# A change to a kernel

A Trainium2 kernel in raw Bass. Each change is traced through the code before it is run; then its result is given, and at the end why.

## The inputs

From the reference program:

~~~python
D_MODEL = 1024
BATCH = 1
SEQ = 512
DEPTH = 2
GLA_HEADS = 4
GLA_DK = 64
GLA_DV = 128
GLA_GATE_RANK = 16
GLA_GATE_TAU = 16.0
GLA_CHUNK = 64
ATT_HEADS = 8
ATT_HD = 64
DILATED_BRANCHES = ((128, 1), (512, 4), (2048, 16))
GLA_QK_W = GLA_HEADS * GLA_DK
GLA_V_W = GLA_HEADS * GLA_DV
ATT_W = ATT_HEADS * ATT_HD
AB_IN_W = 2 * GLA_QK_W + 2 * GLA_V_W + GLA_GATE_RANK + 3 * ATT_W
AB_OUT_W = GLA_V_W + ATT_W
D_RNN = 1024
RNN_BLOCKS = 8
RNN_BLOCK_W = D_RNN // RNN_BLOCKS
CONV_W = 4
LRU_C = 8.0
PEER_HEADS = 8
PEER_NKEYS = 128
PEER_EXPERTS = PEER_NKEYS * PEER_NKEYS
PEER_DQ = 256
PEER_TOPK = 16
PEER_BLOCK = 128
NORM_EPS = 1e-6
N_EVEN = (DEPTH + 1) // 2
N_ODD = DEPTH // 2
kernel_name = "hybrid_gla_dilated_rglru_peer"
_drawn_inputs = setup_inputs
def setup_inputs(seed: int = 0) -> dict:
    key = jax.random.key(seed)
    ks = jax.random.split(key, 24)
    nrm = jax.random.normal
    D = D_MODEL
    lru_u = jax.random.uniform(ks[14], (N_ODD, D_RNN), minval=0.9, maxval=0.999)
    lru_a = lru_u ** (1.0 / LRU_C)
    return {
        "x": nrm(ks[0], (BATCH, SEQ, D), jnp.float32),
        "mix_norm": 1.0 + 0.02 * nrm(ks[1], (DEPTH, D)),
        "ffn_norm": 1.0 + 0.02 * nrm(ks[2], (DEPTH, D)),
        "ab_w_in": nrm(ks[3], (N_EVEN, D, AB_IN_W)) * D ** -0.5,
        "gla_w_alpha": nrm(ks[4], (N_EVEN, GLA_GATE_RANK, GLA_QK_W)) * GLA_GATE_RANK ** -0.5,
        "gla_b_alpha": 0.1 * nrm(ks[5], (N_EVEN, GLA_QK_W)),
        "gla_head_gain": 1.0 + 0.02 * nrm(ks[6], (N_EVEN, GLA_V_W)),
        "ab_w_out": nrm(ks[7], (N_EVEN, AB_OUT_W, D)) * AB_OUT_W ** -0.5,
        "c_w_in": nrm(ks[8], (N_ODD, D, 2 * D_RNN)) * D ** -0.5,
        "c_conv_w": nrm(ks[9], (N_ODD, CONV_W, D_RNN)) * CONV_W ** -0.5,
        "c_conv_b": 0.02 * nrm(ks[10], (N_ODD, D_RNN)),
        "c_w_rgate": nrm(ks[11], (N_ODD, RNN_BLOCKS, RNN_BLOCK_W, RNN_BLOCK_W)) * RNN_BLOCK_W ** -0.5,
        "c_b_rgate": 0.02 * nrm(ks[12], (N_ODD, D_RNN)),
        "c_w_igate": nrm(ks[13], (N_ODD, RNN_BLOCKS, RNN_BLOCK_W, RNN_BLOCK_W)) * RNN_BLOCK_W ** -0.5,
        "c_b_igate": 0.02 * nrm(ks[15], (N_ODD, D_RNN)),
        "c_lambda": jnp.log(lru_a) - jnp.log1p(-lru_a),
        "c_w_out": nrm(ks[16], (N_ODD, D_RNN, D)) * D_RNN ** -0.5,
        "peer_w_query": nrm(ks[17], (DEPTH, D, PEER_HEADS * PEER_DQ)) * D ** -0.5,
        "peer_sub_keys": nrm(ks[18], (DEPTH, PEER_HEADS, 2, PEER_NKEYS, PEER_DQ // 2)) * (PEER_DQ // 2) ** -0.5,
        "peer_u": nrm(ks[19], (DEPTH, PEER_EXPERTS, D)) * D ** -0.5,
        "peer_v": nrm(ks[20], (DEPTH, PEER_EXPERTS, D)) * (PEER_HEADS * PEER_TOPK) ** -0.5,
        "final_norm": 1.0 + 0.02 * nrm(ks[21], (D,)),
    }
def setup_inputs(seed=0):
    import zlib
    import numpy as np
    out = dict(_drawn_inputs(seed))
    spreads = {}
    factors = {'ffn_norm': 6.536,
     'gla_b_alpha': 2.842,
     'gla_head_gain': 5.704,
     'c_b_rgate': 64.0,
     'c_b_igate': 39.407,
     'final_norm': 7.54}
    for name, (base, spread) in spreads.items():
        noise = np.random.default_rng([zlib.crc32(name.encode()), seed]).standard_normal(out[name].shape)
        drawn = base * np.exp(spread * noise) if base else spread * noise
        out[name] = __import__('jax').numpy.asarray(drawn.astype(out[name].dtype))
    for name, factor in factors.items():
        out[name] = (out[name] * factor).astype(out[name].dtype)
    return out
~~~

## The kernel

This version passes the check below. Parts that the changes do not touch are left out, as marked.

~~~python
import math
from contextlib import ExitStack
import numpy as np
import concourse.bass as bass
from concourse import mybir
F32 = mybir.dt.float32
I32 = mybir.dt.int32
U32 = mybir.dt.uint32
ALU = mybir.AluOpType
ACT = mybir.ActivationFunctionType
AX = mybir.AxisListType
P = 128
D = 1024
KD = D // P
T = 512
NT = T // P
EPS = 1e-6
BC = 256
GH, GDK, GDV, GRANK, GCHUNK = 4, 64, 128, 16, 64
GPAIRS = GH * GDK // P
GV_W = GH * GDV
# ... lines 22 to 27 left out
PH, PK, NKEYS = 8, 16, 128
HK = PH * PK
# ... lines 30 to 33 left out
NEG = -3.0e38
# ... lines 35 to 48 left out
    def sb(self, name, shape, dt=F32):
        return self.stack.enter_context(self.nc.sbuf_tensor(f"{self.name}_{name}", shape, dt))
    def at(self, name, place, shape, dt=F32):
# ... lines 52 to 54 left out
    def sem(self, name):
        return self.nc.alloc_semaphore(f"{self.name}_{name}")
# ... lines 57 to 59 left out
BUFS = 7
DIAGS = 3
HALF = T // 2
# ... lines 63 to 66 left out
    def part(self, name, first, shape, dt=F32):
        assert first + math.prod(shape[1:]) <= self.words, (name, first, shape)
        return self.s.at(name, self.base + first * 4, shape, dt)
    def sb(self, name, shape, dt=F32):
        first = self.next
        self.next = first + -(-math.prod(shape[1:]) // 8) * 8
        return self.part(name, first, shape, dt)
class Choice:
    PAIRS = PH // 2
    def __init__(self, nc, s, consts, scores, room):
        self.nc, self.iota, self.scores = nc, consts["iota"], scores
        self.work = room.sb("work", [P, 2, NKEYS])
        self.cv, self.ci = (room.sb(f"cand_{x}", [P, 2, NCAND]) for x in ("sum", "id"))
        self.at = room.sb("cand_at", [P, NCAND])
        at_pick = room.next
        self.pick = [room.sb(f"pick{k}", [P, PK, NCAND]) for k in range(2)]
        self.topf = room.part("topf", at_pick, [P, 4, PK])
        self.spare = room.part("cand_left", at_pick + PK * NCAND, [P, 2, NCAND])
        self.top = room.sb("top", [P, 2 * PH, PK])
        self.topi = room.sb("topi", [P, 2 * PH, PK], U32)
        self.best = room.sb("best", [P, PH, PK])
        self.posi = room.sb("posi", [P, 2, PK], U32)
        self.posf = room.sb("posf", [P, 2, PK])
        self.idf = room.sb("idf", [P, 2 * PK])
        self.idi = room.sb("idi", [P, 2, HK], I32)
        self.gate = room.sb("gate", [P, 2, HK])
# ... lines 93 to 100 stand in the diff
        dve.wait_ge(self.chain, self.links)
        self.nc.vector.memset(self.tick[:], 0.0)
    def best_of(self, dve, lists):
        nc, low, high = self.nc, slice(0, 8), slice(8, 16)
        for values, _, best, _ in lists:
            last = nc.vector.max(best[:, low], values)
        self.link(dve, last)
        for values, copy, best, _ in lists:
            last = nc.vector.match_replace(copy, best[:, low], values, NEG)
        for values, copy, best, at in lists:
            last = nc.vector.max_index(at[:, low], best[:, low], values)
        self.link(dve, last)
        for _, copy, best, _ in lists:
            last = nc.vector.max(best[:, high], copy)
        self.link(dve, last)
        for _, copy, best, at in lists:
            last = nc.vector.max_index(at[:, high], best[:, high], copy)
        self.link(dve, last)
    def positions(self):
# ... lines 120 to 159 stand in the diff
    def exponentials(self, act, p, g):
        act.wait_ge(self.diff, p * self.PAIRS + g + 1)
        heads = self.best[:, 2 * g:2 * g + 2]
        self.nc.scalar.activation(heads, heads, ACT.Exp).then_inc(self.exped, 1)
    def gates(self, dve, p, g):
        nc, heads = self.nc, slice(2 * g, 2 * g + 2)
        dve.wait_ge(self.exped, p * self.PAIRS + g + 1)
# ... lines 167 to 184 left out
class Experts:
    def __init__(self, nc, s, choice, A, consts, bank, resid, scale, gain_rows, ring, room):
        self.nc, self.choice, self.ident, self.ps, self.resid, self.scale = nc, choice, consts["ident"], bank, resid, scale
        self.uv, self.gain, self.ring = (A["uv0"], A["uv1"]), gain_rows, ring
        self.bufs = len(ring)
        self.hid = room.sb("hid", [P, HK])
        self.act_out = room.sb("act_out", [P, HK])
# ... lines 192 to 204 stand in the diff
                nc.gpsimd.indirect_dma_start(self.ring[n % self.bufs], None, self.uv[p // NT],
                                             bass.IndirectOffsetOnAxis(self.choice.idi[:, p % 2, k:k + 1], 0)).then_inc(
                                                 self.landed[n % self.bufs], 16)
    def row_inputs(self, dve, p):
        c = p % NT
        dve.wait_ge(self.gain_in, 16 if p < NT else 48)
        if p:
            dve.wait_ge(self.dotted, p * HK)
        self.nc.vector.scalar_tensor_tensor(self.ps[:, 6:8], self.resid[:, c].rearrange("p (a d) -> p a d", a=2), self.scale(p),
                                            self.gain[p // NT].rearrange("p (a d) -> p a d", a=2), ALU.mult, ALU.mult).then_inc(self.x_there, 1)
        dve.wait_ge(self.x_there, p + 1)
    def dot(self, dve, p, k):
# ... lines 217 to 219 left out
        self.nc.vector.tensor_tensor_reduce(out=row, in0=row, in1=self.ps[:, 6:8], scale=1.0, scalar=0.0, op0=ALU.mult, op1=ALU.add,
                                            accum_out=self.hid[:, k:k + 1]).then_inc(self.dotted, 1)
# ... lines 222 to 224 left out
    def place(self, dve, p, k):
        n = p * HK + k
        dve.wait_ge(self.gelued, n + 1)
        if k % (2 * PK) == 0:
            dve.wait_ge(self.choice.gated, p * self.choice.PAIRS + k // (2 * PK) + 1)
        if n >= DIAGS:
            dve.wait_ge(self.v_done, n - DIAGS + 1)
        self.nc.vector.tensor_scalar(self.diagonal[:, n % DIAGS], self.ident[:], self.act_out[:, k:k + 1],
                                     self.choice.gate[:, p % 2, k:k + 1], ALU.mult, ALU.mult).then_inc(self.placed, 1)
    def add(self, dve, p):
        dve.wait_ge(self.v_done, (p + 1) * HK)
# ... lines 236 to 241 stand in the diff
            pe.wait_ge(self.added, p)
        pe.wait_ge(self.placed, n + 1)
        wide = T if k == 0 else BC
        for a in range(D // wide):
# ... lines 246 to 251 stand in the diff
        self.nc, self.bufs, self.ps = nc, bufs, bank
        self.count = len(bufs)
        self.used, self.taken = s.sem("w_used"), s.sem("w_taken")
        self.loaded = [s.sem(f"w_loaded{k}") for k in range(self.count)]
    def load(self, sp, b, src):
        if b >= self.count:
            sp.wait_ge(self.used, b - self.count + 1)
        sp.dma_start(self.bufs[b % self.count], src).then_inc(self.loaded[b % self.count], 16)
    PIECES = 2 * KD
    def product(self, pe, b, xT, by_row, pieces=range(PIECES)):
        nc = self.nc
        w = self.bufs[b % self.count].rearrange("p (k c) -> p k c", k=KD)
        for n in pieces:
            a, d = divmod(n, KD)
            out, cols = self.ps[:, b % 2, a * HALF:(a + 1) * HALF], slice(a * P, (a + 1) * P)
# ... lines 267 to 280 left out
        self.nc, self.resid, self.gains, self.ident, self.ps = nc, resid, gains, ident, bank
        self.ss, self.ms, self.root, self.rs = (s.sb(f"n_{x}", [P, 8, 2]) for x in ("ss", "ms", "root", "rs"))
        self.squared, self.mean, self.rooted, self.scaled, self.normed, self.turned, self.x_there = (
            s.sem(f"n_{x}") for x in ("squared", "mean", "rooted", "scaled", "normed", "turned", "x_there"))
# ... lines 285 to 302 left out
    def mean_dve(self, dve, n):
        dve.wait_ge(self.squared, 2 * n + 2)
        self.nc.vector.tensor_scalar(self.ms[:, n], self.ss[:, n], 1.0 / D, EPS, ALU.mult, ALU.add).then_inc(self.mean, 1)
# ... lines 306 to 324 left out
class Tail:
    def __init__(self, nc, s, A, layer, out_blocks, firsts, weights, norms, bank, resid, scores, keys, q, rows, xT, choice):
        self.nc, self.layer, self.firsts, self.w, self.norms, self.ps, self.resid = nc, layer, firsts, weights, norms, bank, resid
        self.out_blocks, self.query_blocks, self.keys_dram = out_blocks, A["w_query"][layer], A["keysT"][layer]
        self.scores, self.keys, self.q, self.rows, self.xT, self.choice = scores, keys, q, rows, xT, choice
# ... lines 330 to 352 left out
    def act_scores(self, act, hf, i):
        m = hf * PH + i
        act.wait_ge(self.s_done, m + 1)
        if i == 0 and self.layer:
            act.wait_ge(self.choice.chosen, (2 * hf + 2) * self.choice.PAIRS)
        if i == 0:
            act.wait_ge(self.norms.scaled, self.n(hf) + 1)
        for t in range(2):
            last = self.nc.scalar.activation(self.scores[:, 2 * hf + t, 2 * i:2 * i + 2].rearrange("p o c -> p (o c)"),
                                             self.ps[:, 2 + m % 2, t * 2 * NKEYS:(t + 1) * 2 * NKEYS], ACT.Copy,
                                             scale=self.norms.rs[:, self.n(hf), t:t + 1])
        last.then_inc(self.s_taken, 1)
# ... lines 365 to 377 left out
    def pe_turn(self, pe, hf, i):
        pe.wait_ge(self.w.taken, self.firsts[hf] + i + 1)
        self.norms.turn_sums(pe, self.n(hf), i)
    def pe_query(self, pe, hf, i):
        if i == 0:
            pe.wait_ge(self.norms.x_there, KD * (self.n(hf) + 1))
# ... lines 384 to 395 stand in the diff
        pe.wait_ge(self.w.taken, self.firsts[hf] + 4 + i + 1)
        if m == 0:
# ... lines 398 to 406 left out
class First:
# ... lines 408 to 411 left out
    A_BANK, KV_BANK, O_BANK = ((2, 3), (2, 3)), ((5, 6), (2, 3)), ((4, 7), (2, 3))
    BIASES = (0, 0, 0, 2, 3, 4, 6, 7, 8, 8, 8, 8)
    def __init__(self, nc, s, A, weights, norms, bank, resid, ident, place, own, rows):
        self.nc, self.A, self.w, self.norms, self.ps, self.resid, self.ident = nc, A, weights, norms, bank, resid, ident
        self.mixed = rows, own("mixed", 0, [P, 2, D])[0]
# ... lines 417 to 419 left out
        self.gg = place("gla_gate", 4096, [P, 2, GV_W])
# ... lines 421 to 429 left out
        self.head_gain = place("head_gain", 15872, [P, GV_W])
        self.w_rank = place("w_rank", 16384, [P, KD, GRANK])
        self.b_alpha = place("b_alpha", 16512, [P, GPAIRS])
        M = GPAIRS
# ... lines 434 to 440 stand in the diff
        self.mixT = own("mixT", 0, [P, KD, HALF])
        self.ss, self.root = s.sb("gla_ss", [P, 2, GH]), s.sb("gla_root", [P, 2, GH])
        self.mx, self.nb, self.den, self.rden = (s.sb(f"att_{x}", [P, 2 * 2 * AH]) for x in ("mx", "nb", "den", "rden"))
        names = ("consts ranked glr z_done zb absd ed lnd scand expd ended eke_d ke_there k_turned rows_there dec_there a_done masked kv_done "
# ... lines 445 to 454 left out
    def link(self, dve, ins):
        self.links += 1
        ins.then_inc(self.chain, 1)
        dve.wait_ge(self.chain, self.links)
    def sp_constants(self, sp):
        A = self.A
        for dst, src in ((self.scan_mask[:], A["scan_mask"].partition_broadcast(P)), (self.causal[:], A["causal"]), (self.w_alpha[:], A["w_alpha"]),
                         (self.head_gain[:], A["head_gain"].partition_broadcast(P)), (self.w_rank[:], A["w_glr"]), (self.b_alpha[:], A["b_alpha"])):
# ... lines 463 to 465 left out
    def until(self, g, kind):
        return self.FIRST[g] + (kind - 6 * g) % self.IN + 1
# ... lines 468 to 524 left out
    def gla_out_pe(self, pe, g, t):
        if t == 0:
            pe.wait_ge(self.states, g + 1)
        pe.wait_ge(self.masked, 2 * g + t + 1)
        if t:
            pe.wait_ge(self.o_taken, 2 * g + t)
        for h in range(GH):
            m, hh = h // 2, h % 2
            r, cols, o = slice(GDK * hh, GDK * hh + GDK), slice(m * GDV, (m + 1) * GDV), self.O_BANK[g][hh]
            last = self.nc.tensor.matmul(self.ps[:, o, cols], self.att[:, t, h], self.gv[:, t, h * GDV:(h + 1) * GDV], start=True, stop=False)
            for c in (2 * t, 2 * t + 1):
                half = GCHUNK * (c % 2)
                last = self.nc.tensor.matmul(self.ps[half:half + GCHUNK, o, cols], self.qd[g][r, m, c * GCHUNK:(c + 1) * GCHUNK],
                                             self.state[r, m, c], start=False, stop=True)
        last.then_inc(self.o_done, 1)
# ... lines 540 to 547 left out
    def att_pe(self, pe, g, u):
# ... lines 549 to 569 left out
        if u >= 2:
# ... lines 571 to 576 left out
                                        self.av[:, k, h * AHD:(h + 1) * AHD], start=k == 0, stop=k == t)
# ... lines 578 to 585 stand in the diff
            if d % 2 == 1:
                last.then_inc(self.m_turned, 1)
    def out_wait_pe(self, pe, g):
        pe.wait_ge(self.m_there, 4 * (g + 1))
    def in_act(self, act, g, i):
# ... lines 591 to 593 left out
        heads, cols = slice(2 * (kind // 3), 2 * (kind // 3) + 2), slice((kind % 2) * HALF, (kind % 2 + 1) * HALF)
        dst = (self.aq[:, heads] if kind in (0, 3) else self.ak[:, heads, g * HALF:(g + 1) * HALF] if kind in (1, 4) else
# ... lines 596 to 609 left out
    def gla_decays_act(self, act, g):
        nc = self.nc
        act.wait_ge(self.scand, GPAIRS * (g + 1))
        nc.scalar.activation(self.e[g][:], self.b[g][:], ACT.Exp, scale=1.0 / GATE_TAU).then_inc(self.expd, 1)
        nc.scalar.activation(self.ln[g][:], self.b[g][:], ACT.Exp, scale=-1.0 / GATE_TAU).then_inc(self.expd, 1)
        act.wait_ge(self.ended, g + 1)
        nc.scalar.activation(self.zt[g][:], self.zt[g][:], ACT.Exp, scale=1.0 / GATE_TAU).then_inc(self.eke_d, 1)
    def gla_rows_act(self, act, g):
# ... lines 618 to 627 stand in the diff
        lo = self.O_BANK[g]
        for a in range(2):
            ins = self.nc.scalar.activation(o[:, a], self.ps[:, lo[a], 0:GPAIRS * GDV].rearrange("p (m v) -> p m v", v=GDV), ACT.Copy)
        ins.then_inc(self.o_taken, 1)
    def gla_root_act(self, act, g):
        act.wait_ge(self.ssd, g + 1)
        self.nc.scalar.activation(self.root[:], self.ss[:], ACT.Sqrt).then_inc(self.rooted, 1)
    def att_exp_act(self, act, g, u):
# ... lines 636 to 641 left out
        nc.scalar.activation(self.pr[:, x % 2, 0:w], self.sc[:, x % 2, 0:w], ACT.Exp, bias=self.nb[:, x:x + 1], scale=float(AHD) ** -0.5,
                             accum_out=self.den[:, x:x + 1]).then_inc(self.prob, 1)
    def att_keep_act(self, act, g, u):
# ... lines 645 to 648 left out
        if u >= 2:
# ... lines 650 to 657 stand in the diff
        self.nc.vector.memset(self.att[:], 0.0)
        self.nc.vector.memset(self.state[:, :, 0], 0.0)
# ... lines 660 to 691 left out
    def gla_states_dve(self, dve, g):
# ... lines 693 to 695 left out
        for c in range(chunks):
            for m in range(GPAIRS):
                at = m * HALF + c // 2 * GDV
                new, end = self.ps[:, self.KV_BANK[g][c % 2], at:at + GDV], (c + 1) * GCHUNK - 1
                last = nc.vector.scalar_tensor_tensor(self.state[:, m, c + 1], self.state[:, m, c], self.e[g][:, m, end:end + 1], new,
                                                      ALU.mult, ALU.add)
# ... lines 702 to 729 stand in the diff
            h, tl, t, x = self.unit(g, u)
# ... lines 731 to 735 left out
            nc.vector.tensor_tensor_reduce(out=self.sc[:, x % 2, 0:w], in0=self.raw(g, x, t), in1=self.bias[:, h % 2, T - w:T],
                                           scale=1.0, scalar=NEG, op0=ALU.add, op1=ALU.max,
                                           accum_out=self.mx[:, x:x + 1]).then_inc(self.biased, 1)
# ... lines 739 to 749 left out
class Recurrent:
# ... lines 751 to 753 left out
        self.nc, self.A, self.w, self.norms, self.tail, self.ps, self.xT, self.xb, self.gb, self.xc = nc, A, weights, norms, tail, bank, xT, xb, gb, xc
        self.ig, self.av, self.rg, self.rows, self.wr, self.wi, self.experts = ig, av, gb, rows, wr, wi, experts
# ... lines 756 to 765 left out
    def link(self, dve, ins):
        self.links += 1
        ins.then_inc(self.chain, 1)
        dve.wait_ge(self.chain, self.links)
    def sp_constants(self, sp):
        A = self.A
        for dst, src in ((self.wr[:], A["w_rgate"]), (self.wi[:], A["w_igate"]), (self.cw[:], A["conv_w"]),
                         (self.vec[:, 0], A["conv_b"]), (self.vec[:, 1], A["b_rgate"]), (self.vec[:, 2], A["b_igate"]),
                         (self.vec[:, 3], A["lam"])):
# ... lines 775 to 828 left out
        last = CONV - 1
# ... lines 830 to 908 left out
    def gates_pe(self, pe, hf, g):
# ... lines 910 to 912 left out
        if g >= 2:
            pe.wait_ge(self.gated, hf * RT + g - 1)
        elif g == 0:
            pe.wait_ge(self.norms.x_there, KD * (5 + 2 * hf))
        nc.tensor.matmul(self.ps[:, 2 + g % 2, 0:HALF], self.wr[:, g], self.xc[:, g], start=True, stop=True)
        nc.tensor.matmul(self.ps[:, 2 + g % 2, HALF:], self.wi[:, g], self.xc[:, g], start=True, stop=True).then_inc(self.g_done, 1)
class Final:
    def __init__(self, nc, s, resid, out, rows, gain, experts):
# ... lines 921 to 933 stand in the diff
    def root_act(self, act, c):
        act.wait_ge(self.mean, c + 1)
        self.nc.scalar.activation(self.root[:, c:c + 1], self.ms[:, c:c + 1], ACT.Sqrt).then_inc(self.rooted, 1)
    def mean_dve(self, dve, c):
        dve.wait_ge(self.squared, c + 1)
        self.nc.vector.tensor_scalar(self.ms[:, c:c + 1], self.ss[:, c:c + 1], 1.0 / D, EPS, ALU.mult, ALU.add).then_inc(self.mean, 1)
    def dve(self, dve, c):
        nc = self.nc
        dve.wait_ge(self.rooted, c + 1)
        nc.vector.reciprocal(self.rs[:, c:c + 1], self.root[:, c:c + 1]).then_inc(self.scaled, 1)
        dve.wait_ge(self.scaled, c + 1)
        nc.vector.scalar_tensor_tensor(self.rows[:, c], self.resid[:, c], self.rs[:, c:c + 1], self.gain, ALU.mult,
                                       ALU.mult).then_inc(self.there, 1)
# ... lines 947 to 962 left out
def trunk(nc, A, out):
    with Scope(nc, "main") as s:
        resid = s.sb("resid", [P, NT, D])
# ... lines 966 to 974 left out
        own = lambda name, at, shape: [part(f"{name}{k}", 4096 * k + at, shape) for k in range(2)]
        room.next = 8192 + 16520
        wbuf = room.sb("w_block", [P, 2, KD * BC])
        choice = Choice(nc, s, consts, scores, room)
        gain0 = room.sb("gain0", [P, D])
        weights = Weights(nc, s, [wbuf[:, k] for k in range(2)], bank)
        norms = Norms(nc, s, resid, gains, ident, bank)
        ring = room.sb("ring", [P, BUFS, 2 * D])
        mix0 = First(nc, s, A, weights, norms, bank, resid, ident, place, own, ring[:, 0].rearrange("p (t d) -> p t d", t=2))
        keys = place("keys", 12800, [P, 2 * PH * NKEYS])
        tail0 = Tail(nc, s, A, 0, A["w_out0"], (12, 36), weights, norms, bank, resid, scores, keys, place("q0", 4096, [P, 2, 2, HALF]),
# ... lines 986 to 993 left out
        scale = lambda p: norms.rs[:, p // 2 * 2 + 1, p % 2:p % 2 + 1]
        experts = Experts(nc, s, choice, A, consts, bank, resid, scale, gain_rows, [ring[:, k] for k in range(BUFS)], room)
        mix1 = Recurrent(nc, s, A, weights, norms, tail1, bank, xT, xb, own("gate_x", 0, [P, RT, HALF]), xc, own("i_gate", 2048, [P, RT, HALF]),
# ... lines 997 to 1008 stand in the diff
                mix0.sp_in(sp, 0, i)
            mix0.sp_constants(sp)
            sp.dma_start(resid[:, 2:4], x[:, 2:4]).then_inc(loaded[1], 16)
            sp.dma_start(iota[:], A["iota"].partition_broadcast(P)).then_inc(loaded[1], 16)
            tail0.sp_keys(sp)
            sp.dma_start(gain_rows[0], A["ffn_rows"][0].partition_broadcast(P)).then_inc(experts.gain_in, 16)
            for g in range(2):
                heads = 0
# ... lines 1017 to 1039 left out
            final.sp(sp)
        @block.gpsimd
        def _(pool):
# ... lines 1043 to 1053 stand in the diff
                    mix0.in_act(act, 0, n // weights.PIECES)
                if n == 33:
                    mix0.rank_act(act, 0)
                if n == 41:
                    mix0.gla_logs_act(act, 0)
                if n == 52:
# ... lines 1060 to 1073 stand in the diff
            tail0.act_squares(act, 0)
            norms.root_mean(act, 1)
            act.wait_ge(loaded[1], 32)
            for t in range(2):
                norms.squares(act, 2, mix0.rows[1], t)
            norms.root_mean(act, 2)
# ... lines 1080 to 1089 stand in the diff
                for k in range(HK):
                    experts.activate(act, p, k)
# ... lines 1092 to 1094 left out
                    if p == 0:
# ... lines 1096 to 1109 left out
                        if k == 70:
                            mix0.gla_rows_act(act, 1)
# ... lines 1112 to 1118 stand in the diff
                        if p * HK + k == ends(0, IN_AT, i) + 3:
                            mix0.in_act(act, 1, i)
# ... lines 1121 to 1128 left out
                    if p in tails:
                        tail, half = tails[p]
# ... lines 1131 to 1166 left out
                    if p == 2 * NT - 1:
                        if k in (10, 20, 30):
# ... lines 1169 to 1178 stand in the diff
            dve.wait_ge(mix0.consts, mix0.CONSTS)
            mix0.gla_z_dve(dve, 0)
            mix0.gla_scan_dve(dve, 0)
            for u in range(2 * AH + 2):
                mix0.att_dve(dve, 0, u)
                if u == 13:
                    mix0.gla_keys_dve(dve, 0)
# ... lines 1186 to 1195 stand in the diff
                norms.mean_dve(dve, n)
                norms.scale_dve(dve, n)
# ... lines 1198 to 1211 stand in the diff
                if p:
                    experts.row_inputs(dve, p)
                for k in range(HK):
# ... lines 1215 to 1221 left out
                    for q, at in sights(p, k):
                        for i in range(PH):
                            if at == HEAD_AT[q][i]:
                                if q % 2:
                                    choice.head(dve, q % NT, i)
                                else:
                                    tail, half = tails[q - 1]
                                    tail.rank_dve(dve, half, i)
# ... lines 1230 to 1236 stand in the diff
                        if k in (13, 29, 45):
                            choice.greatest(dve, k // 16 + 1)
# ... lines 1239 to 1254 left out
                        if k == 74:
                            mix0.gla_states_dve(dve, 1)
# ... lines 1257 to 1267 stand in the diff
                            mix0.att_dve(dve, 1, u)
                    if p in tails:
                        tail, half = tails[p]
# ... lines 1271 to 1296 left out
                    if p == 2 * NT - 1:
                        if k in (12, 22, 32):
                            final.mean_dve(dve, k // 10 - 1)
# ... lines 1300 to 1311 stand in the diff
                if n == 31:
                    mix0.rank_pe(pe, 0)
# ... lines 1314 to 1319 left out
                    mix0.gla_turn_pe(pe, 0)
                if n == 148:
# ... lines 1322 to 1329 stand in the diff
                tail0.pe_out(pe, 0, i, mix0.mixT[0])
# ... lines 1331 to 1338 stand in the diff
            for p in range(2 * NT):
                hf = 0 if p < NT else 1
                for k in range(HK):
                    experts.sum_rows(pe, p, k)
                    if p == 0:
                        if k == 0:
                            pe.wait_ge(norms.x_there, KD * 3)
# ... lines 1346 to 1397 left out
def kernel(**inputs):
# ... lines 1399 to 1411 left out
    wide = range(0, D, BC)
# ... lines 1413 to 1454 left out
    for name, a in arrays.items():
        feed[f"in_{name}"] = np.ascontiguousarray(a)
        A[name] = nc.dram_tensor(f"in_{name}", a.shape, mybir.dt.from_np(a.dtype), kind="ExternalInput").ap()
# ... lines 1458 to 1461 left out
~~~

## The check

Each version is built for the chip and then run in the instruction-level simulator with its race detector on. The run must end, and the outputs must be finite and agree with the reference within bounds. A version can fail by a data race, a semaphore race, a deadlock, NaN or inf, wrong values, a read of memory that it has not written, or a refusal by the build. The simulator fills memory that was never written with NaN and refuses most reads of bytes that still belong to an earlier tile. The race detector takes semaphore waits and drains, with what follows from them, as order. Queue order serves between TensorE's matmuls and transposes, except in the row-tile case below; on another engine it does not order a compute instruction's write after an earlier compute instruction's read, whatever the distance. It also counts as data races, when nothing orders them, two engines on one PSUM bank and 32-partition quadrant, reads included; two matmuls from different row tiles of one tiling mode into one bank and quadrant; and two Pool instructions in which different Q7 cores both read or both write the same 16 partitions, the cores being counted from each operand's start partition. A wait on an engine's compute instruction covers its earlier compute instructions. Most reads of SBUF or PSUM bytes last written under another tensor's name are refused, padding included.

## Change 1, to the kernel above

~~~diff
--- before.py
+++ after.py
@@ -93,8 +93,8 @@
         self.den = room.sb("den", [P, PH])
         self.tick = room.sb("tick", [P, 1])
         self.links = 0
-        self.chain, self.diff, self.exped, self.chosen, self.gated = (
-            s.sem(f"choice_{x}") for x in ("chain", "diff", "exped", "chosen", "gated"))
+        self.chain, self.diff, self.exped, self.first, self.chosen, self.gated = (
+            s.sem(f"choice_{x}") for x in ("chain", "diff", "exped", "first", "chosen", "gated"))
     def link(self, dve, ins):
         self.links += 1
         ins.then_inc(self.chain, 1)
@@ -120,40 +120,46 @@
         self.nc.vector.tensor_copy(self.at[:], self.iota[:, 0:NCAND])
     def head(self, dve, c, i):
         self.best_of(dve, [(self.scores[:, c, a], self.work[:, a % 2], self.top[:, a], self.topi[:, a]) for a in (2 * i, 2 * i + 1)])
-    def candidates(self, dve, g):
-        nc, halves = self.nc, slice(4 * g, 4 * g + 4)
-        self.link(dve, nc.vector.tensor_copy(self.topf[:], self.topi[:, halves]))
-        tf = self.topf[:].rearrange("p (h o) k -> p h o k", o=2)
+    def candidates(self, dve, g, ks=range(2)):
+        nc, n, of = self.nc, len(ks), slice(ks[0], ks[-1] + 1)
+        halves, own = slice(4 * g + 2 * ks[0], 4 * g + 2 * ks[-1] + 2), self.topf[:, 2 * ks[0]:2 * ks[-1] + 2]
+        self.link(dve, nc.vector.tensor_copy(own, self.topi[:, halves]))
+        tf = own.rearrange("p (h o) k -> p h o k", o=2)
         tv = self.top[:, halves].rearrange("p (h o) k -> p h o k", o=2)
         self.link(dve, nc.vector.tensor_scalar(tf[:, :, 0], tf[:, :, 0], float(NKEYS), None, ALU.mult))
         for src, dst in ((tv, self.cv), (tf, self.ci)):
             for a0, na, nb, at in CAND:
-                out = dst[:, :, at:at + na * nb].rearrange("p h (a b) -> p h a b", a=na)
-                one = src[:, :, 0, a0:a0 + na].unsqueeze(3).to_broadcast([P, 2, na, nb])
-                two = src[:, :, 1, 0:nb].unsqueeze(2).to_broadcast([P, 2, na, nb])
+                out = dst[:, of, at:at + na * nb].rearrange("p h (a b) -> p h a b", a=na)
+                one = src[:, :, 0, a0:a0 + na].unsqueeze(3).to_broadcast([P, n, na, nb])
+                two = src[:, :, 1, 0:nb].unsqueeze(2).to_broadcast([P, n, na, nb])
                 last = nc.vector.tensor_tensor(out, one, two, ALU.add)
         self.link(dve, last)
-    def greatest(self, dve, g):
-        self.best_of(dve, [(self.cv[:, k], self.spare[:, k], self.best[:, 2 * g + k], self.posi[:, k]) for k in range(2)])
-        self.link(dve, self.nc.vector.tensor_copy(self.posf[:], self.posi[:]))
-    def places(self, dve):
+    def greatest(self, dve, g, ks=range(2)):
+        of = slice(ks[0], ks[-1] + 1)
+        self.best_of(dve, [(self.cv[:, k], self.spare[:, k], self.best[:, 2 * g + k], self.posi[:, k]) for k in ks])
+        self.link(dve, self.nc.vector.tensor_copy(self.posf[:, of], self.posi[:, of]))
+    def places(self, dve, ks=range(2)):
         at = self.at[:].unsqueeze(1).to_broadcast([P, PK, NCAND])
-        for k in range(2):
+        for k in ks:
             pos = self.posf[:, k].unsqueeze(2).to_broadcast([P, PK, NCAND])
             last = self.nc.vector.tensor_tensor(self.pick[k][:], pos, at, ALU.is_equal)
         self.link(dve, last)
-    def picked(self, dve):
-        for k in range(2):
+    def picked(self, dve, ks=range(2)):
+        for k in ks:
             ids = self.ci[:, k].unsqueeze(1).to_broadcast([P, PK, NCAND])
             last = self.nc.vector.tensor_tensor(self.pick[k][:], self.pick[k][:], ids, ALU.mult)
         self.link(dve, last)
-    def numbers(self, dve, p, g):
+    def numbers(self, dve, p, g, ks=range(2)):
         nc = self.nc
-        for k in range(2):
+        for k in ks:
             last = nc.vector.tensor_reduce(self.idf[:, k * PK:(k + 1) * PK], self.pick[k][:], AX.X, ALU.add)
         self.link(dve, last)
-        slots, heads = slice(2 * g * PK, (2 * g + 2) * PK), slice(2 * g, 2 * g + 2)
-        nc.vector.tensor_copy(self.idi[:, p % 2, slots], self.idf[:]).then_inc(self.chosen, 1)
+        slots, heads = slice((2 * g + ks[0]) * PK, (2 * g + ks[-1] + 1) * PK), slice(2 * g, 2 * g + 2)
+        copied = nc.vector.tensor_copy(self.idi[:, p % 2, slots], self.idf[:, ks[0] * PK:(ks[-1] + 1) * PK])
+        if ks[-1] == 0:
+            copied.then_inc(self.first, 1)
+            return
+        copied.then_inc(self.chosen, 1)
         first = self.best[:, heads, 0:1].to_broadcast([P, 2, PK - 1])
         self.link(dve, nc.vector.tensor_tensor(self.best[:, heads, 1:], self.best[:, heads, 1:], first, ALU.subtract))
         nc.vector.memset(self.best[:, heads, 0:1], 0.0).then_inc(self.diff, 1)
@@ -192,13 +198,16 @@
         self.diagonal = room.sb("diagonal", [P, DIAGS, P])
         (self.gain_in, self.x_there, self.dotted, self.gelued, self.placed, self.v_done, self.added) = (s.sem(f"e_{x}") for x in (
              "gain_in", "x_there", "dotted", "gelued", "placed", "v_done", "added"))
+        self.half_done, self.half_added = s.sem("e_half_done"), s.sem("e_half_added")
         self.landed = [s.sem(f"landed{k}") for k in range(self.bufs)]
     def pool(self, pool):
         nc = self.nc
         for p in range(2 * NT):
             for k in range(HK):
                 n = p * HK + k
-                if k % (2 * PK) == 0:
+                if n == 0:
+                    pool.wait_ge(self.choice.first, 1)
+                elif n == PK or k % (2 * PK) == 0:
                     pool.wait_ge(self.choice.chosen, p * self.choice.PAIRS + k // (2 * PK) + 1)
                 if n >= self.bufs:
                     pool.wait_ge(self.v_done, n - self.bufs + 1)
@@ -236,6 +245,13 @@
         rows = self.resid[:, p % NT].rearrange("p (a d) -> p a d", a=2)
         self.nc.vector.tensor_tensor(rows, self.ps[:, 4:6], rows, ALU.add).then_inc(self.added, 1)
         dve.wait_ge(self.added, p + 1)
+    def add_halves(self, dve):
+        dve.wait_ge(self.half_done, 1)
+        for a in range(2):
+            if a:
+                dve.wait_ge(self.v_done, 2 * NT * HK)
+            half = self.resid[:, NT - 1, a * T:(a + 1) * T]
+            self.nc.vector.tensor_tensor(half, self.ps[:, 4 + a], half, ALU.add).then_inc(self.half_added, 1)
     def sum_rows(self, pe, p, k):
         n = p * HK + k
         if k == 0 and p:
@@ -246,6 +262,8 @@
             at = a * wide
             last = self.nc.tensor.matmul(self.ps[:, 4 + at // T, at % T:at % T + wide], self.diagonal[:, n % DIAGS],
                                          self.ring[n % self.bufs][:, D + at:D + at + wide], start=k == 0, stop=k == HK - 1 and at % T + wide == T)
+            if n == 2 * NT * HK - 1 and at + wide == T:
+                last.then_inc(self.half_done, 1)
         last.then_inc(self.v_done, 1)
 class Weights:
     def __init__(self, nc, s, bufs, bank):
@@ -384,12 +402,12 @@
         self.w.product(pe, self.firsts[hf] + 4 + i, self.xT, False)
         if i:
             self.pe_scores(pe, hf, i - 1)
-    def pe_query_piece(self, pe, hf, x):
+    def pe_query_piece(self, pe, hf, x, scores_at=7):
         i, n = divmod(x, self.w.PIECES)
         if x == 0:
             pe.wait_ge(self.norms.x_there, KD * (self.n(hf) + 1))
         self.w.product(pe, self.firsts[hf] + 4 + i, self.xT, False, (n,))
-        if n == 7 and i:
+        if n == scores_at and i:
             self.pe_scores(pe, hf, i - 1)
     def pe_scores(self, pe, hf, i):
         m = hf * PH + i
@@ -434,7 +452,7 @@
         self.rows = own("rows", 0, [P, 2, D])
         self.zt, self.e, self.ln, self.b, self.qd, self.ki, self.ke = (own(f"gla_{x}", 512 * k, [P, M, HALF]) for k, x in enumerate((
             "z", "e", "ln", "b", "qd", "ki", "ke")))
-        self.sg = own("gla_sg", 1024, [P, 2, GV_W])
+        self.sg = own("gla_sg", 2048, [P, 2, GV_W])
         self.keN = own("gla_k_rows", 3584, [P, 2, M, P])
         self.sq = own("gla_sq", 2048, [P, 2, GV_W])
         self.sc, self.pr, self.pT, self.bias = (own(f"att_{x}", 1024 * k, [P, 2, T])[1] for k, x in enumerate(("s", "p", "pT", "bias")))
@@ -578,8 +596,9 @@
             last.then_inc(self.av_done, 1)
     def mix_turn_pe(self, pe, g):
         pe.wait_ge(self.av_taken, (g + 1) * 2 * AH)
-        pe.wait_ge(self.gla_done, g + 1)
-        for d in range(KD):
+        for d in (4, 5, 6, 7, 0, 1, 2, 3):
+            if d == 0:
+                pe.wait_ge(self.gla_done, g + 1)
             for t in range(2):
                 at = (d % 2) * HALF + t * P
                 last = self.nc.tensor.transpose(self.ps[:, d // 2, at:at + P], self.mixed[g][:, t, d * P:(d + 1) * P], self.ident[:])
@@ -618,10 +637,11 @@
         act.wait_ge(self.k_turned, g + 1)
         self.nc.scalar.activation(self.keN[g][:].rearrange("p t m k -> p m t k"),
                                   self.ps[:, self.T_BANK[g]].rearrange("p (m t k) -> p m t k", m=GPAIRS, t=2), ACT.Copy).then_inc(self.rows_there, 1)
-    def gla_silu_act(self, act, g):
-        act.wait_ge(self.dec_there, g + 1)
-        act.wait_ge(self.w.taken, self.until(g, 11))
-        self.nc.scalar.activation(self.sg[g][:], self.gg[:], ACT.Sigmoid).then_inc(self.silu, 1)
+    def gla_silu_act(self, act, g, c):
+        act.wait_ge(self.ssd, g + 1)
+        act.wait_ge(self.w.taken, self.until(g, 10 + c))
+        cols = slice(c * BC, (c + 1) * BC)
+        self.nc.scalar.activation(self.sg[g][:, :, cols], self.gg[:, :, cols], ACT.Sigmoid).then_inc(self.silu, 1)
     def gla_out_act(self, act, g, t):
         act.wait_ge(self.o_done, 2 * g + t + 1)
         o = self.mixed[g][:, t, 0:GV_W].rearrange("p (m a v) -> p a m v", a=2, v=GDV)
@@ -650,8 +670,8 @@
             act.wait_ge(self.av_done, x - 1)
         nc.scalar.activation(self.pT[:, x % 2, 0:w], self.turned(g, x, t), ACT.Copy).then_inc(self.kept, 1)
     def mix_turn_act(self, act, g):
-        for k in range(4):
-            act.wait_ge(self.m_turned, 4 * g + k + 1)
+        for n, k in enumerate((2, 3, 0, 1)):
+            act.wait_ge(self.m_turned, 4 * g + n + 1)
             self.nc.scalar.activation(self.mixT[g][:, 2 * k:2 * k + 2], self.ps[:, k].rearrange("p (a t) -> p a t", a=2),
                                       ACT.Copy).then_inc(self.m_there, 1)
     def start_dve(self, dve):
@@ -702,28 +722,30 @@
             if c + 1 < chunks:
                 self.link(dve, last)
         last.then_inc(self.states, 1)
-    def gla_gate_dve(self, dve, g):
-        nc, sg = self.nc, self.sg[g][:]
-        dve.wait_ge(self.silu, g + 1)
-        self.link(dve, nc.vector.tensor_tensor(sg, sg, self.gg[:], ALU.mult))
-        self.link(dve, nc.vector.tensor_tensor(sg, sg, self.head_gain[:].unsqueeze(1).to_broadcast([P, 2, GV_W]), ALU.mult))
     def gla_squares_dve(self, dve, g):
         nc, o = self.nc, self.mixed[g][:, :, 0:GV_W]
         dve.wait_ge(self.o_taken, 2 * g + 2)
         self.link(dve, nc.vector.tensor_tensor(self.sq[g][:], o, o, ALU.mult))
         self.link(dve, nc.vector.tensor_reduce(self.ss[:], self.sq[g][:].rearrange("p t (h v) -> p t h v", v=GDV), AX.X, ALU.add))
         nc.vector.tensor_scalar(self.ss[:], self.ss[:], 1.0 / GDV, EPS, ALU.mult, ALU.add).then_inc(self.ssd, 1)
-    def gla_gated_dve(self, dve, g):
-        o = self.mixed[g][:, :, 0:GV_W]
-        self.link(dve, self.nc.vector.tensor_tensor(o, o, self.sg[g][:], ALU.mult))
-    def gla_out_dve(self, dve, g):
+    def gla_gated_dve(self, dve, g, c):
+        dve.wait_ge(self.silu, 2 * g + c + 1)
+        cols = slice(c * BC, (c + 1) * BC)
+        o, sg = self.mixed[g][:, :, cols], self.sg[g][:, :, cols]
+        self.link(dve, self.nc.vector.tensor_tensor(sg, sg, self.gg[:, :, cols], ALU.mult))
+        last = self.nc.vector.tensor_tensor(o, o, sg, ALU.mult)
+        if c:
+            last.then_inc(self.gla_done, 1)
+    def gla_scale_dve(self, dve, g):
         nc = self.nc
         dve.wait_ge(self.rooted, g + 1)
         self.link(dve, nc.vector.reciprocal(self.root[:], self.root[:]))
         for t in range(2):
             of = self.mixed[g][:, t, 0:GV_W].rearrange("p (h v) -> p h v", v=GDV)
             last = nc.vector.tensor_tensor(of, of, self.root[:, t].unsqueeze(2).to_broadcast([P, GH, GDV]), ALU.mult)
-        last.then_inc(self.gla_done, 1)
+        self.link(dve, last)
+        o = self.mixed[g][:, :, 0:GV_W]
+        self.link(dve, nc.vector.tensor_tensor(o, o, self.head_gain[:].unsqueeze(1).to_broadcast([P, 2, GV_W]), ALU.mult))
     def att_dve(self, dve, g, u):
         nc, scale = self.nc, float(AHD) ** -0.5
         if u < 2 * AH:
@@ -921,13 +943,41 @@
         self.nc, self.resid, self.rows, self.gain, self.experts = nc, resid, rows, gain, experts
         self.out = out.rearrange("(t p) d -> p t d", p=P)
         self.ss, self.ms, self.root, self.rs = (s.sb(f"f_{x}", [P, NT]) for x in ("ss", "ms", "root", "rs"))
-        self.squared, self.mean, self.rooted, self.scaled, self.there, self.stored = (s.sem(f"f_{x}") for x in (
-            "squared", "mean", "rooted", "scaled", "there", "stored"))
+        self.one, self.halves = s.sb("f_one", [P, 2]), s.sb("f_halves", [P, 2])
+        self.squared, self.mean, self.rooted, self.scaled, self.there, self.stored, self.one_there = (s.sem(f"f_{x}") for x in (
+            "squared", "mean", "rooted", "scaled", "there", "stored", "one_there"))
     def sp(self, sp):
-        for c in range(NT):
+        for c in range(NT - 1):
             sp.wait_ge(self.there, c + 1)
             sp.dma_start(self.out[:, c], self.rows[:, c]).then_inc(self.stored, 16)
-        sp.wait_ge(self.stored, NT * 16)
+        for a in range(2):
+            sp.wait_ge(self.there, NT + a)
+            sp.dma_start(self.out[:, NT - 1, a * T:(a + 1) * T], self.rows[:, NT - 1, a * T:(a + 1) * T]).then_inc(self.stored, 16)
+        sp.wait_ge(self.stored, (NT + 1) * 16)
+    def start_dve(self, dve):
+        self.nc.vector.memset(self.one[:, 0:1], 1.0).then_inc(self.one_there, 1)
+    def sqrt_act(self, act):
+        act.wait_ge(self.one_there, 1)
+        self.nc.scalar.activation(self.one[:, 1:2], self.one[:, 0:1], ACT.Sqrt)
+    def last_squares_act(self, act):
+        for a in range(2):
+            act.wait_ge(self.experts.half_added, a + 1)
+            cols = slice(a * T, (a + 1) * T)
+            self.nc.scalar.activation(self.rows[:, NT - 1, cols], self.resid[:, NT - 1, cols], ACT.Square, scale=float(D) ** -0.5,
+                                      accum_out=self.halves[:, a:a + 1]).then_inc(self.squared, 1)
+    def last_mean_dve(self, dve):
+        dve.wait_ge(self.squared, NT + 1)
+        self.nc.vector.scalar_tensor_tensor(self.ms[:, NT - 1:NT], self.halves[:, 0:1], EPS, self.halves[:, 1:2], ALU.add,
+                                            ALU.add).then_inc(self.mean, 1)
+    def last_dve(self, dve):
+        nc, c = self.nc, NT - 1
+        dve.wait_ge(self.rooted, NT)
+        nc.vector.reciprocal(self.rs[:, c:c + 1], self.root[:, c:c + 1]).then_inc(self.scaled, 1)
+        dve.wait_ge(self.scaled, NT)
+        for a in range(2):
+            cols = slice(a * T, (a + 1) * T)
+            nc.vector.scalar_tensor_tensor(self.rows[:, c, cols], self.resid[:, c, cols], self.rs[:, c:c + 1], self.gain[:, cols], ALU.mult,
+                                           ALU.mult).then_inc(self.there, 1)
     def squares_act(self, act, c):
         act.wait_ge(self.experts.added, NT + c + 1)
         self.nc.scalar.activation(self.rows[:, c], self.resid[:, c], ACT.Square, accum_out=self.ss[:, c:c + 1]).then_inc(self.squared, 1)
@@ -997,12 +1047,14 @@
                          av, rows1, wr, wi, experts)
         final = Final(nc, s, resid, out, part("f_rows", 0, [P, NT, D]), gain_rows[2], experts)
         loaded = [s.sem(f"loaded{k}") for k in range(2)]
+        x_in = [s.sem(f"x_in{t}") for t in range(2)]
         tails = {1: (tail0, 1), 3: (tail1, 0), 5: (tail1, 1)}
         block = s.block()
         @block.sync
         def _(sp):
             x = A["x"].rearrange("(t p) d -> p t d", p=P)
-            sp.dma_start(resid[:, 0:2], x[:, 0:2]).then_inc(loaded[0], 16)
+            for t in range(2):
+                sp.dma_start(resid[:, t], x[:, t]).then_inc(x_in[t], 16)
             sp.dma_start(ident[:], A["ident"]).then_inc(loaded[0], 16)
             sp.dma_start(gains[:], A["gains"]).then_inc(loaded[0], 16)
             for i in range(2):
@@ -1043,11 +1095,13 @@
             experts.pool(pool)
         @block.scalar
         def _(act):
-            act.wait_ge(loaded[0], 48)
+            final.sqrt_act(act)
             for t in range(2):
+                act.wait_ge(x_in[t], 16)
                 norms.squares(act, 0, mix0.rows[0], t)
             norms.root_mean(act, 0)
             norms.rows_scaled(act, 0, mix0.rows[0])
+            act.wait_ge(loaded[0], 32)
             norms.gains_in(act, 0, mix0.xT)
             for n in range(mix0.IN * weights.PIECES):
                 if n % weights.PIECES == weights.PIECES - 1:
@@ -1060,14 +1114,16 @@
                     mix0.gla_decays_act(act, 0)
                 if n == 143:
                     mix0.gla_rows_act(act, 0)
+                if n in (172, 178):
+                    mix0.gla_out_act(act, 0, n // 178)
+                if n == 186:
+                    mix0.gla_root_act(act, 0)
+                    mix0.gla_silu_act(act, 0, 0)
                 if n % 6 == 5 and 0 <= n // 6 - 8 < 2 * AH:
                     mix0.att_exp_act(act, 0, n // 6 - 8)
                 if n % 6 == 3 and 0 <= n // 6 - 9 < 2 * AH:
                     mix0.att_keep_act(act, 0, n // 6 - 9)
-            mix0.gla_silu_act(act, 0)
-            for t in range(2):
-                mix0.gla_out_act(act, 0, t)
-            mix0.gla_root_act(act, 0)
+            mix0.gla_silu_act(act, 0, 1)
             mix0.mix_turn_act(act, 0)
             for i in range(4):
                 tail0.act_gains(act, 0, i)
@@ -1080,10 +1136,9 @@
             norms.rows_scaled(act, 2, mix0.rows[1])
             for i in range(4):
                 tail0.act_q(act, 0, i)
-                if i:
-                    tail0.act_scores(act, 0, i - 1)
-                if i == 2:
-                    choice.exponentials(act, 0, 0)
+                if i < 3:
+                    tail0.act_scores(act, 0, i)
+            choice.exponentials(act, 0, 0)
             norms.gains_in(act, 2, mix0.xT)
             for p in range(2 * NT):
                 hf = 0 if p < NT else 1
@@ -1112,7 +1167,8 @@
                         if k in (78, 82):
                             mix0.gla_out_act(act, 1, (k - 78) // 4)
                         if k == 86:
-                            mix0.gla_silu_act(act, 1)
+                            mix0.gla_silu_act(act, 1, 0)
+                            mix0.gla_silu_act(act, 1, 1)
                         if k == 88:
                             mix0.gla_root_act(act, 1)
                     for i in range(mix0.IN):
@@ -1169,10 +1225,12 @@
                             final.squares_act(act, k // 10 - 1)
                         if k in (14, 24, 34):
                             final.root_act(act, k // 10 - 1)
-            final.squares_act(act, NT - 1)
+            final.sqrt_act(act)
+            final.last_squares_act(act)
             final.root_act(act, NT - 1)
         @block.vector
         def _(dve):
+            final.start_dve(dve)
             mix0.start_dve(dve)
             norms.mean_dve(dve, 0)
             norms.scale_dve(dve, 0)
@@ -1186,10 +1244,10 @@
                 if u in (15, 16):
                     mix0.gla_mask_dve(dve, 0, u - 15)
             mix0.gla_states_dve(dve, 0)
-            mix0.gla_gate_dve(dve, 0)
             mix0.gla_squares_dve(dve, 0)
-            mix0.gla_gated_dve(dve, 0)
-            mix0.gla_out_dve(dve, 0)
+            mix0.gla_scale_dve(dve, 0)
+            for c in range(2):
+                mix0.gla_gated_dve(dve, 0, c)
             for i in range(4):
                 tail0.out_dve(dve, 0, i)
             for n in (1, 2):
@@ -1198,14 +1256,13 @@
             dve.wait_ge(loaded[1], 32)
             choice.positions()
             experts.row_inputs(dve, 0)
-            for i in range(3):
+            for i in range(2):
                 tail0.rank_dve(dve, 0, i)
-                if i == 1:
-                    choice.candidates(dve, 0)
-                    choice.greatest(dve, 0)
-                    choice.places(dve)
-                    choice.picked(dve)
-                    choice.numbers(dve, 0, 0)
+                choice.candidates(dve, 0, (i,))
+                choice.greatest(dve, 0, (i,))
+                choice.places(dve, (i,))
+                choice.picked(dve, (i,))
+                choice.numbers(dve, 0, 0, (i,))
             choice.gates(dve, 0, 0)
             for p in range(2 * NT):
                 hf = 0 if p < NT else 1
@@ -1230,7 +1287,7 @@
                         for g in range(choice.PAIRS):
                             choice.step(dve, q, g, at - PAIR_AT[q][g])
                     if p == 0:
-                        if k in (9, 17, 25, 33, 41):
+                        if k in (5, 9, 17, 25, 33, 41):
                             tail0.rank_dve(dve, 0, k // 8 + 2)
                         if k in (11, 27, 43):
                             choice.candidates(dve, k // 16 + 1)
@@ -1257,11 +1314,9 @@
                         if k == 85:
                             mix0.gla_squares_dve(dve, 1)
                         if k == 90:
-                            mix0.gla_gate_dve(dve, 1)
-                        if k == 92:
-                            mix0.gla_gated_dve(dve, 1)
-                        if k == 95:
-                            mix0.gla_out_dve(dve, 1)
+                            mix0.gla_scale_dve(dve, 1)
+                        if k in (92, 94):
+                            mix0.gla_gated_dve(dve, 1, (k - 92) // 2)
                     if p == 1:
                         u = (k - ATT_AT - 4) // 2
                         if k % 2 == 0 and 0 <= u < 2 * AH + 2:
@@ -1300,12 +1355,12 @@
                         if k in (17, 27, 37):
                             final.dve(dve, k // 10 - 1)
             experts.place(dve, 2 * NT - 1, HK - 1)
-            experts.add(dve, 2 * NT - 1)
-            final.mean_dve(dve, NT - 1)
-            final.dve(dve, NT - 1)
+            experts.add_halves(dve)
+            final.last_mean_dve(dve)
+            final.last_dve(dve)
         @block.tensor
         def _(pe):
-            pe.wait_ge(loaded[0], 48)
+            pe.wait_ge(loaded[0], 32)
             mix0.turn_pe(pe, 0)
             for n in range(mix0.IN * weights.PIECES):
                 mix0.in_piece(pe, 0, n)
@@ -1322,8 +1377,8 @@
                     mix0.gla_scores_pe(pe, 0, 1)
                 if n == 163:
                     mix0.gla_kv_pe(pe, 0)
-            for t in range(2):
-                mix0.gla_out_pe(pe, 0, t)
+                if n in (169, 174):
+                    mix0.gla_out_pe(pe, 0, n // 174)
             mix0.mix_turn_pe(pe, 0)
             mix0.out_wait_pe(pe, 0)
             for i in range(4):
@@ -1331,8 +1386,8 @@
                 if i:
                     tail0.pe_turn(pe, 0, i - 1)
             tail0.pe_turn(pe, 0, 3)
-            for i in range(4):
-                tail0.pe_query(pe, 0, i)
+            for x in range(4 * weights.PIECES):
+                tail0.pe_query_piece(pe, 0, x, 3)
             pe.wait_ge(tail0.s_taken, 3)
             pe.wait_ge(weights.taken, tail0.firsts[0] + 8)
             mix0.turn_pe(pe, 1)
~~~

### Trace

1. The hunks in order:
   - `choice`: new semaphore `first`. `candidates/greatest/places/picked/numbers` take `ks`, touching slices of `topf`, `cv`, `ci`, `posf`, `idf`, `idi`.
   - Experts: `half_done`, `half_added`, the Pool waits, `add_halves` on banks 4 and 5, and an increment inside `sum_rows`.
   - `pe_query_piece` gains `scores_at`.
   - `gla_sg` moves from word 1024 to 2048.
   - `mix_turn_pe` and `mix_turn_act` take banks 2, 3 before 0, 1.
   - GLA gating: `gla_silu_act`, `gla_gated_dve` in halves, `gla_scale_dve`.
   - Final: `one`, `halves`, `one_there`, last tile in halves.
   - Startup: `x_in[0..1]`, `loaded[0]` now reaches 32.
   - Placement in the ACT, DVE and PE streams of GLA output 0, queries, scores, rank 2 and the final part.

2. `ks` slices. With `(0,)` and g=0, `halves` is 0:2, `own` is `topf[:,0:2]`, `of` is 0:1. With `(1,)` they are 2:4, 2:4, 1:2. With `range(2)` they are the old 4g:4g+4, 0:4, 0:2. `idi` slots are 0:16, 16:32, and 32g:32g+32. Shapes agree with `[P, n, na, nb]`.

3. Does running the steps twice damage the overlay? `topf` lies on `pick[0]` and `spare` on `pick[1]`. In round two `tensor_copy(own, ...)` rewrites `topf[:,2:4]` after round one's `tensor_reduce` of `pick[0]`, which is linked. Only these fresh bytes are read under the name `topf`. `match_replace` writes `spare[:,1]`, it is read, then linked, then `pick[1]` is written whole. The unlinked copy for `first` reads `idf[0:16]`, and round two writes `idf[16:32]`. Later rewrites follow many links. It holds.

4. Pool waits. At n=0 it waits `first >= 1`, and rows 0 to 15 read only slots 0:16. At n=16 it waits `chosen >= 1`, raised by the `(1,)` copy. At n=32 it waits 2; for p=1, k=0 it waits 5. `chosen` still gains one per pair. The first gather overwrites `ring[:,0]`, which is `mixed[0]`: its PE reads precede the output product, the norms and the first scores that `rank_dve` needs. Ordered.

5. Query and score order. PE now runs scores 0, 1, 2 after piece 3 of blocks 1, 2, 3. ACT runs q0, s0, q1, s1, q2, s2, q3. Is there a cycle? Scores 0 need q0 taken, done before ACT waits for `s_done` 1. PE needs only the start of block 1, whose bank differs from block 0's. Block 2 needs q0's bank taken, block 3 needs q1's; both are earlier on ACT. Should q have two slots, q2 follows ACT's wait on scores 0 and q3 its wait on scores 1. `exponentials` then waits `diff >= 1`, which needs heads 0 and 1 only. Its later place blocks nothing DVE needs earlier. Rank 2 is at k=5 (5//8+2=2), rank 3 at 9, before `candidates` for pair 1 at 11.

6. GLA output 0 inside the loop. PE at 169 gives t=0, at 174 t=1; ACT at 172 gives 0, at 178 gives 1. PE t=0 waits `states >= 1`: DVE reaches it after all `att_dve`, the masks and the kv product of 163. PE t=1 waits `o_taken >= 1` from ACT 172, which waits `o_done >= 1` from PE 169. No later piece is in that loop. Banks 4 and 7: DVE finishes attention before `states`, ACT's printed attention steps end by n=147 and PE waits on their results. The bank choice of attention itself is left out; DVE's position covers its reads.

7. Moved `sg`. It has 1024 words, 2048:3072, over `qd` (2048:2560), `ki` (2560:3072) and `sq`. ACT writes it after `ssd >= g+1`. That follows the reduce of `sq`, and `o_taken` 2g+2, hence all PE reads of `qd` and `ki`. Each half is written as `sg` before its read. In half 1 it shares words with `att_pT`; group 1's `pT` writes follow p=1 attention, which DVE starts after the gating at 94. The old place would have met `mixT` (0:2048); the new one does not. `mixT[0]` covers `zt`, `e`, `ln`, `b`, whose last DVE reads precede `ssd`, on which ACT has waited.

8. Gating counts. `silu` is 1, 2 for group 0 and 3, 4 for group 1, matching `2*g+c+1`. `until(0,10)` is 11 if FIRST[0] is 0, and ACT's block 10 is at 175, before 186. The product is o·root·gain·sigmoid(gg)·gg, with each dependent pair linked. `gla_done` on c=1 covers c=0. Group 1's overwrite of `gg` comes after ACT's `m_turned` waits, which follow `gla_done` 1. At p=0, ACT 86 waits for DVE's squares at 85; DVE 90 waits for ACT's root at 88, and DVE 92 for ACT 86. `activate` 88 needs only dot 88. No cycle.

9. Mix turn. d=4..7 go to banks 2 and 3 and read only attention columns after `av_taken`. Then `gla_done` comes before banks 0 and 1, so block 11's evacuation (`taken` through `silu`) is still covered. ACT reads banks 2, 3, 0, 1 on counts 1 to 4, the order of increments. For group 1 the O reads of banks 2, 3 precede p=1 attention on both ACT and DVE, so `av_taken` covers them.

10. Last tile. At n=1023 `wide` is 256; `half_done` falls on at=256, the end of bank 4. DVE reads bank 4 while PE writes bank 5, and waits `v_done` 1024 before bank 5. `squared` goes 3, 4, 5 and is awaited at 5. `mean`, `rooted`, `scaled` reach 4. `there` reaches 4 and 5 for the two stores, and `stored` is 80. Squares scaled by D^-0.5 sum to the mean, then EPS. `added` stops at 7, the greatest value printed waits ask for.

11. Startup. ACT waits on each `x_in` before that tile; `ident` and `gains` make 32, awaited in full by ACT before `gains_in` and by PE. `one[:,0]` is set by DVE before `sqrt_act`. Its second write of column 1 comes after ACT's waits on later work of its own.

12. Space: the new tensors hold 16 bytes, up to 64 if padded to 32 each. The full total cannot be formed, as several sizes are left out. Six semaphores minus none are added plus two `x_in`, in all eight against the 256 on the core, of which some are reserved; the prior count is left out.

13. Forecast. The riskiest access is `sg` written over `sq`, `qd` and `ki`, closed by `act.wait_ge(self.ssd, g + 1)`. The next is the read of bank 4, closed by `half_done`. No fault follows from the printed lines, so a pass is expected. What remains is hidden bank use and hidden waits.

Verdict before the run: it passes the check (chance of passing: 82 in 100).

### Result

The version passed the check. It also gave the right result on a Trainium2 chip.

## Why change 1 passed

A near version failed with a data race:

~~~text
RaceCondition: Single-core race (core 0)
WRITE(main_mixT0_119) without proper synchronization with prior op WRITE(main_gla_sg0_105) which is DVE instruction #112, but this WRITE is only synchronized with DVE instructions through #107.
Prior Instruction I-7700 : DVE TensorTensor wait:S[main_m_silu]>=1 out=[dt.float32@main_gla_sg0_105_set:[[1024, 128], [512, 2], [1, 256]]] in=[dt.float32@main_gla_sg0_105_set:[[1024, 128], [512, 2], [1, 256]], dt.float32@main_gla_gate_76_set:[[1024, 128], [512, 2], [1, 256]]] op=AluOpType.mult  update:S[main_m_chain]++1
[cut]
~~~

From that version to this one:

~~~diff
--- before.py
+++ after.py
@@ -453,5 +453,5 @@
         self.zt, self.e, self.ln, self.b, self.qd, self.ki, self.ke = (own(f"gla_{x}", 512 * k, [P, M, HALF]) for k, x in enumerate((
             "z", "e", "ln", "b", "qd", "ki", "ke")))
-        self.sg = own("gla_sg", 1024, [P, 2, GV_W])
+        self.sg = own("gla_sg", 2048, [P, 2, GV_W])
         self.keN = own("gla_k_rows", 3584, [P, 2, M, P])
         self.sq = own("gla_sq", 2048, [P, 2, GV_W])
@@ -639,5 +639,5 @@
                                   self.ps[:, self.T_BANK[g]].rearrange("p (m t k) -> p m t k", m=GPAIRS, t=2), ACT.Copy).then_inc(self.rows_there, 1)
     def gla_silu_act(self, act, g, c):
-        act.wait_ge(self.dec_there, g + 1)
+        act.wait_ge(self.ssd, g + 1)
         act.wait_ge(self.w.taken, self.until(g, 10 + c))
         cols = slice(c * BC, (c + 1) * BC)
~~~

The risky place is the new order in `mix_turn_pe`. It turns d = 4 to 7 after `av_taken` alone and waits for `gla_done` only at `d == 0`. ACT's first two writes of `mixT` wait for `m_turned` 1 and 2, so they can run while DVE still gates. They fill `mixT[:, 4:8]`, words 1024 to 2047 of the half (8 x 256 = 2048 words in all).

The near version kept `gla_sg` at word 1024, 1024 words long: the same words. Its message names a write of `main_mixT0_119` against DVE's TensorTensor into `main_gla_sg0_105`, which is `sg * gg` of the first column half. The mixT write was ordered with DVE only through #107, and that product is #112. In the kernel before the change every turn followed `gla_done`, so the shared words were safe.

Here `own("gla_sg", 2048, ...)` puts sg at 2048 to 3071, clear of mixT. Those words belong to `sq`, `qd` and `ki`. `act.wait_ge(self.ssd, g + 1)` makes the sigmoid follow the reduce of `sq` and, through `o_taken`, PE's reads of `qd`. The old `dec_there` wait would not cover the squares; that mix is not run. The deciding rule is the stated check: accesses to the same bytes, at least one of them a write, must be ordered.

The trace in hindsight. Step 7 decided it: it found that the old place meets `mixT` and that `ssd` guards the new one. Step 9 gave the other half, that banks 2 and 3 are turned before `gla_done`, but did not join it to the mixT writes. Step 12 is false: "Six semaphores minus none are added plus two `x_in`, in all eight". The change adds `first`, `half_done`, `half_added` and `one_there`, four, plus two `x_in`, six in all. Steps 5, 6, 8 and 12 leaned on left-out lines: the q slots, attention's banks, `FIRST[0]` and `activate`, and the totals. The pass settles in the simulator the doubts about hidden waits and bank use; the build settles space and semaphores. The correct chip run is separate evidence.

To carry over. When a wait is moved later inside a loop so that some trips run early, list what the consumers of those trips write and check each overlaid buffer that the old wait protected, in words, against the instructions still running.
